# A change to a kernel

A Trainium2 kernel in raw Bass. Each change is traced through the code before it is run; then its result is given, and at the end why.

## The inputs

From the reference program:

~~~python
D_MODEL = 1024
BATCH = 1
SEQ = 1024
DEPTH = 1
DEC_BATCH = 8
DEC_SEQ = 8
PAST_LEN = 1024
PAGE_SIZE = 128
N_HEADS = 8
QK_NOPE = 64
QK_ROPE = 32
V_HEAD = 64
Q_RANK = 384
KV_RANK = 256
MLA_WIDTH = N_HEADS * V_HEAD
QK_SCALE = (QK_NOPE + QK_ROPE) ** -0.5
ROPE_BASE = 10000.0
Q_BLOCK = 128
N_GROUPS = 8
GROUP_DIM = 64
GMLP_WIDTH = N_GROUPS * GROUP_DIM
CHUNK = 128
OFF_KV = Q_RANK
OFF_KR = OFF_KV + KV_RANK
OFF_G = OFF_KR + QK_ROPE
IN_COLS = OFF_G + 2 * GMLP_WIDTH
MIX_WIDTH = MLA_WIDTH + GMLP_WIDTH
D_FF = -(-8 * D_MODEL // (3 * 256)) * 256
EPS = 1e-6
kernel_name = "hymba_mla_gmlp_decoder_step"
_drawn_inputs = setup_inputs
def setup_inputs(seed: int = 0) -> dict:
    key = jax.random.key(seed)
    ks = iter(jax.random.split(key, 32))
    f32 = jnp.float32
    def nrm(shape, scale):
        return jax.random.normal(next(ks), shape, f32) * scale
    def gain(shape):
        return 1.0 + 0.05 * jax.random.normal(next(ks), shape, f32)
    n_pages = PAST_LEN // PAGE_SIZE
    n_used = DEC_BATCH * n_pages
    n_pool = n_used + (n_used + 3) // 4
    page_table = jax.random.permutation(next(ks), n_pool)[:n_used].reshape(DEC_BATCH, n_pages).astype(jnp.int32)
    return {
        "x_prompt": nrm((BATCH, SEQ, D_MODEL), 1.0),
        "x_sample": nrm((DEC_BATCH, DEC_SEQ, D_MODEL), 1.0),
        "cache_ckv": nrm((DEPTH, n_pool, PAGE_SIZE, KV_RANK), 1.0),
        "cache_krope": nrm((DEPTH, n_pool, PAGE_SIZE, QK_ROPE), 1.0),
        "page_table": page_table,
        "norm1_g": gain((DEPTH, D_MODEL)),
        "w_in": nrm((DEPTH, D_MODEL, IN_COLS), D_MODEL ** -0.5),
        "q_norm_g": gain((DEPTH, Q_RANK)),
        "w_q_up": nrm((DEPTH, Q_RANK, N_HEADS * (QK_NOPE + QK_ROPE)), Q_RANK ** -0.5),
        "kv_norm_g": gain((DEPTH, KV_RANK)),
        "w_uk": nrm((DEPTH, KV_RANK, N_HEADS, QK_NOPE), KV_RANK ** -0.5),
        "w_uv": nrm((DEPTH, KV_RANK, N_HEADS, V_HEAD), KV_RANK ** -0.5),
        "v_norm_g": gain((DEPTH, GMLP_WIDTH)),
        "v_norm_b": nrm((DEPTH, GMLP_WIDTH), 0.02),
        "w_spatial": nrm((DEPTH, N_GROUPS, CHUNK, CHUNK), CHUNK ** -0.5),
        "b_spatial": 1.0 + nrm((DEPTH, N_GROUPS, CHUNK), 0.1),
        "out_norm_mla_g": gain((DEPTH, MLA_WIDTH)),
        "out_norm_gmlp_g": gain((DEPTH, GMLP_WIDTH)),
        "w_out": nrm((DEPTH, MIX_WIDTH, D_MODEL), MIX_WIDTH ** -0.5),
        "norm2_g": gain((DEPTH, D_MODEL)),
        "w_gate": nrm((DEPTH, D_MODEL, D_FF), D_MODEL ** -0.5),
        "w_up": nrm((DEPTH, D_MODEL, D_FF), D_MODEL ** -0.5),
        "w_down": nrm((DEPTH, D_FF, D_MODEL), D_FF ** -0.5),
        "final_norm_g": gain((D_MODEL,)),
    }
def setup_inputs(seed=0):
    import zlib
    import numpy as np
    out = dict(_drawn_inputs(seed))
    spreads = {}
    factors = {'v_norm_b': 2.873}
    for name, (base, spread) in spreads.items():
        noise = np.random.default_rng([zlib.crc32(name.encode()), seed]).standard_normal(out[name].shape)
        drawn = base * np.exp(spread * noise) if base else spread * noise
        out[name] = __import__('jax').numpy.asarray(drawn.astype(out[name].dtype))
    for name, factor in factors.items():
        out[name] = (out[name] * factor).astype(out[name].dtype)
    return out
~~~

## The kernel

This version passes the check below. Parts that the changes do not touch are left out, as marked.

~~~python
from contextlib import ExitStack
import concourse.bass as bass
from concourse import mybir
F32 = mybir.dt.float32
F32R = mybir.dt.float32r
I32 = mybir.dt.int32
ALU = mybir.AluOpType
ACT = mybir.ActivationFunctionType
AX = mybir.AxisListType
P = 128
D = 1024
SEQ = 1024
NB, TS = 8, 8
NS = NB * TS
T = SEQ + NS
KD = D // P
H = 8
NOPE, ROPE, VH = 64, 32, 64
QK = NOPE + ROPE
QR, KVR = 384, 256
KQ, KC = QR // P, KVR // P
G, GD = 8, 64
GW = G * GD
KG = GW // P
FF = 2816
NF = FF // P
PAGES, PAGE, POOL = 8, 128, 80
EPS = 1e-6
SCALE = QK ** -0.5
CH = [(0, 384), (384, 384), (768, 320)]
NC = len(CH)
NT = 9
PAIRS = H // 2
UNITS = 4 * PAIRS
REC = 2 * KVR
CB = 3
NEW = PAGES * PAGE
GEN = 2 * NC + 2
N_V, N_SP, N_U, N_IN = 0, 4, 5, 9
# ... lines 40 to 45 stand in the diff
def tr_count(u):
    return 12 * (u // 2) + 4 * (u % 2)
def gens_at(u, kt):
    return range(2 * kt, 2 * kt + 2) if u % 4 == 3 and u + 1 < UNITS and kt < 4 else ()
def row_at(u, kt):
    qi = kt - (4 if u % 4 == 3 else 0)
    return qi if u + 1 < UNITS and 0 <= qi < 4 else None
def prob_at(qt):
    return P * (qt * (qt + 1) // 2)
def build(nc, d):
    ctx = ExitStack()
    with ctx:
        class Region:
            def __init__(self, start, end=None):
                self.start, self.here, self.end = start, start, end
            def put(self, name, shape, dt=F32):
                n = 4
                for s in shape[1:]:
                    n *= s
                t = nc.alloc_sbuf_tensor_at(name, shape, dt, offset=self.here)
                self.here += (n + 31) // 32 * 32
                assert self.end is None or self.here <= self.end, name
                return t
        small = Region((nc.sbuf_base + 63) // 64 * 64)
        ident = small.put("ident", [P, P])
# ... lines 71 to 74 left out
        rs = small.put("rs", [P, 384])
# ... lines 76 to 81 left out
        g_mla, g_gmlp = small.put("g_mla", [P, KG]), small.put("g_gmlp", [P, KG])
# ... lines 83 to 89 left out
        A0 = (small.here + 63) // 64 * 64
        B0 = A0 + 8 * T * KD
        C0 = B0 + 8 * T * KD
        W0 = C0 + 4 * T * KD + 1024
        R0 = W0 + 4 * 4096
        assert R0 + 2 * 4096 <= nc.sbuf_usable_end, (R0 + 8192, nc.sbuf_usable_end)
        raw = Region(R0).put("raw", [P, 2, 1024])
        reg = Region(W0, R0)
# ... lines 98 to 100 left out
        reg = Region(W0, R0)
# ... lines 102 to 104 left out
        reg = Region(A0, B0)
        hH, hL = reg.put("hH", [P, KD, T], F32R), reg.put("hL", [P, KD, T], F32R)
        reg = Region(B0, C0)
        vwH, vwL = reg.put("vwH", [P, KD, GW], F32R), reg.put("vwL", [P, KD, GW], F32R)
        sq0 = Region(reg.here, C0).put("sq0", [P, KD, 384])
        vH, vL = reg.put("vH", [P, NT, GW], F32R), reg.put("vL", [P, NT, GW], F32R)
        mix = Region(B0).put("mix", [P, NT, GW])
        gT = Region(C0 - 4 * KG * T, C0).put("gT", [P, KG, T])
        x1 = Region(C0, W0).put("x1", [P, KD, T])
        reg = Region(C0, W0)
        uwH, uwL = reg.put("uwH", [P, KD, GW], F32R), reg.put("uwL", [P, KD, GW], F32R)
        reg = Region(B0, C0 - 4 * KG * T)
        cqH, cqL = reg.put("cqH", [P, KQ, T], F32R), reg.put("cqL", [P, KQ, T], F32R)
        PT0 = reg.here
        cq = Region(PT0).put("cq", [P, KQ, T])
        pTH, pTL = reg.put("pTH", [P, 4, 512], F32R), reg.put("pTL", [P, 4, 512], F32R)
        PT1 = reg.here
        ckv = reg.put("ckv", [P, KC, T])
        uvH = reg.put("uvH", [P, KC, P], F32R)
        reg = Region(C0, W0)
        sq1 = Region(C0).put("sq1", [P, KQ, 384])
        aT = reg.put("aT", [P, KG, T])
        ckH, ckL = reg.put("ckH", [P, KC, T], F32R), reg.put("ckL", [P, KC, T], F32R)
        uvL = reg.put("uvL", [P, KC, P], F32R)
        reg = Region(A0, B0)
        kH, kL = reg.put("kH", [P, 2, SEQ], F32R), reg.put("kL", [P, 2, SEQ], F32R)
        qH, qL = reg.put("qH", [P, 2, SEQ], F32R), reg.put("qL", [P, 2, SEQ], F32R)
        hvH, hvL = reg.put("hvH", [P, 8, P], F32R), reg.put("hvL", [P, 8, P], F32R)
        prob = reg.put("prob", [P, prob_at(8)])
        KR0 = reg.here
        kr = reg.put("kr", [P, T])
        qt_ = reg.put("qt", [P, 2, 384])
# ... lines 137 to 154 stand in the diff
        h2H, h2L = reg.put("h2H", [P, KD, T], F32R), reg.put("h2L", [P, KD, T], F32R)
        sq3 = Region(B0).put("sq3", [P, KD, 384])
        reg = Region(A0, B0)
        upH, upL, dnH, dnL = ([reg.put(f"{n}{s}", [P, 1024], F32R) for s in range(2)]
                              for n in ("upH", "upL", "dnH", "dnL"))
        acH, acL = reg.put("acH", [P, 2, T], F32R), reg.put("acL", [P, 2, T], F32R)
        st, av = reg.put("st", [P, 2, 384]), reg.put("av", [P, 2, 384])
        htmp = reg.put("htmp", [P, 4, 384])
        ps = ctx.enter_context(nc.psum_tensor("ps", [P, 8, 512], F32))
# ... lines 164 to 170 stand in the diff
        cp_full = [sem(f"cp_full{s}") for s in range(CB)]
        out_v, out_ckv, out_kr, out_y = sem("out_v"), sem("out_ckv"), sem("out_kr"), sem("out_y")
        made, made_r, sp_masked, split_seen, split_hi, split_lo = (
            sem(n) for n in ("made", "made_r", "sp_masked", "split_seen", "split_hi", "split_lo"))
        n1_sq, n1_ss, n1_std, n1_inv, n1_x, n1_hi, n1_lo = (
            sem("n1_" + n) for n in ("sq", "ss", "std", "inv", "x", "hi", "lo"))
        v_ready, v_gelu, v_b1, v_b2, v_ve, v_rv, v_n1, v_n2, v_fin, v_hi, v_lo = (
            sem("v_" + n) for n in ("ready", "gelu", "b1", "b2", "ve", "rv", "n1", "n2", "fin", "hi", "lo"))
        sp_ready, sp_free = sem("sp_ready"), sem("sp_free")
        u_ready, u_gelu, u_g, u_sq, u_ve, u_rv, u_gn, u_tr, u_out = (
            sem("u_" + n) for n in ("ready", "gelu", "g", "sq", "ve", "rv", "gn", "tr", "out"))
        z_ready, z_free = sem("z_ready"), sem("z_free")
        kr_a, kr_ok, kr_hi, kr_lo = sem("kr_a"), sem("kr_ok"), sem("kr_hi"), sem("kr_lo")
        n2_sq, n2_ss, n2_std, n2_inv, n2_x, n2_hi, n2_lo = (
            sem("n2_" + n) for n in ("sq", "ss", "std", "inv", "x", "hi", "lo"))
        gen_ready, gen_free, gen_hi = sem("gen_ready"), sem("gen_free"), sem("gen_hi")
        q_nope, q_cos, q_rope, q_hi, q_lo, q_s = (
            sem("q_" + n) for n in ("nope", "cos", "rope", "hi", "lo", "s"))
        vg_ready, vg_hi, vg_free = sem("vg_ready"), sem("vg_hi"), sem("vg_free")
        s_ready, s_mx, s_nm, s_exp, s_rc, s_pn, s_pd = (
            sem("s_" + n) for n in ("ready", "mx", "nm", "exp", "rc", "pn", "pd"))
        t_ready, t_hi, t_free, pv_x, o_free = (sem(n) for n in ("t_ready", "t_hi", "t_free", "pv_x", "o_free"))
        q4_ready, q4_e = sem("q4_ready"), sem("q4_e")
        s4_ready, s4_mk, s4_mx, s4_nm, s4_exp, s4_rc, s4_n = (
            sem("s4_" + n) for n in ("ready", "mk", "mx", "nm", "exp", "rc", "n"))
        t4_ready, t4_a, t4_b, pv4, o4, a4, a4_e = (
            sem(n) for n in ("t4_ready", "t4_a", "t4_b", "pv4", "o4", "a4", "a4_e"))
        n3_sq, n3_ss, n3_std, n3_inv, n3_x = (sem("n3_" + n) for n in ("sq", "ss", "std", "inv", "x"))
        m_hi, m_lo, w_ready, w_free = sem("m_hi"), sem("m_lo"), sem("w_ready"), sem("w_free")
        n4_sq, n4_ss, n4_std, n4_inv = (sem("n4_" + n) for n in ("sq", "ss", "std", "inv"))
        h2_x, h2_hi, h2_lo = sem("h2_x"), sem("h2_hi"), sem("h2_lo")
        gu_ready, f_silu, f_act, f_hi, f_lo, dn_ready, y_free = (
            sem(n) for n in ("gu_ready", "f_silu", "f_act", "f_hi", "f_lo", "dn_ready", "y_free"))
# ... lines 204 to 211 left out
        def _(sp_):
# ... lines 213 to 222 left out
            for t, name in const_loads:
                full = tuple(slice(None) for _ in t.shape)
                sp_.dma_start(t[full], d[name]).then_inc(ld_const, 16)
# ... lines 226 to 230 left out
            sp_.wait_ge(v_fin, NT)
            sp_.dma_start(d["v_out"], vt[0:NS, 2, :]).then_inc(out_v, 16)
            sp_.dma_start(cs[:, :], d["cs"]).then_inc(ld_cs, 16)
            for m in range(KQ + KC + 1):
                piece(N_IN + m, d["w_in"][m])
            for p in range(PAIRS):
                piece(N_HEAD + 2 * p, d["w_qk"][p])
                piece(N_HEAD + 2 * p + 1, d["w_uv"][p], KC * P)
                if p == 0:
                    sp_.wait_ge(n2_x, KQ * NC + KC * NC)
                    sp_.dma_start(d["ckv_out"], ckv[:, :, :]).then_inc(out_ckv, 16)
                    sp_.wait_ge(kr_ok, NC)
                    sp_.dma_start(d["kr_out"], kr[NOPE:QK, :]).then_inc(out_kr, 16)
            for m in range(2):
                piece(N_OUT + m, d["w_out"][m])
            def fetch(b, latents, ropes):
                for j in range(PAGES):
                    page = sp_.value_load(pages[0:1, b * PAGES + j:b * PAGES + j + 1],
                                          min_val=0, max_val=POOL - 1)
                    if latents:
                        src = d["cache"][bass.ds(page, 1), :, :].rearrange("a p n -> (a p) n")
                        sp_.dma_start(cp[b % CB][:, j, :], src).then_inc(cp_full[b % CB], 16)
                    if ropes:
                        src = d["cache_r"][bass.ds(page, 1), :, :].rearrange("a p n -> (a p) n")
                        sp_.dma_start(cpr[NOPE:QK, b % CB, j, :], src).then_inc(cp_full[b % CB], 16)
# ... lines 256 to 273 stand in the diff
                    n = N_FF + j
                    sp_.wait_ge(split_lo, BODY * i + (n - 1))
                    src = d["w_ff"][bass.ds(BODY * i + j, 1), :, :].rearrange("a p n -> (a p) n")
                    sp_.dma_start(raw[:, n % 2, :], src).then_inc(raw_full[n % 2], 16)
            for c, (c0, n) in enumerate(CH):
                sp_.wait_ge(n5_x, KD * (c + 1))
                sp_.dma_start(d["y"][:, :, c0:c0 + n], x2[:, :, c0:c0 + n]).then_inc(out_y, 16)
            sp_.wait_ge(out_v, 16)
            sp_.wait_ge(out_ckv, 16)
            sp_.wait_ge(out_kr, 16)
            sp_.wait_ge(out_y, 16 * NC)
        @block.gpsimd
        def _(pool):
            def split(n, hi, lo, width=1024, turns=0, i=0):
# ... lines 288 to 291 left out
                pool.tensor_scalar(hi, r, 1.0, 0.0, ALU.mult, ALU.add).then_inc(split_hi, 1)
                pool.wait_ge(split_hi, n + 1 + turns * i)
                pool.tensor_tensor(lo, r, hi, ALU.subtract).then_inc(split_lo, 1)
# ... lines 295 to 305 left out
            pool.wait_ge(ld_const, CONST)
# ... lines 307 to 409 left out
        def _(pe):
# ... lines 411 to 414 left out
            def sum_squares(out, sq, k):
                for j in range(k):
                    m = nc.tensor.matmul(out, ones[:, :], sq[:, j, :], start=j == 0, stop=j == k - 1)
                return m
# ... lines 419 to 423 left out
            for t in range(NT):
# ... lines 425 to 429 left out
                for k in range(KD):
                    last = mm3(ps[0:m, b, :], hH[:, k, cols], hL[:, k, cols], vwH[:, k, :], vwL[:, k, :],
# ... lines 432 to 448 left out
            for g in range(G):
                last = nc.tensor.matmul(ps[0:NS, 4, GD * g:GD * g + GD], wbd[:, g, :],
# ... lines 451 to 454 left out
            for t in range(NT + 2):
                if t < NT:
# ... lines 457 to 460 left out
                    for k in range(KD):
                        last = mm3(ps[0:m, b, :], hH[:, k, cols], hL[:, k, cols], uwH[:, k, :], uwL[:, k, :],
                                   k == 0, k == KD - 1)
                    last.then_inc(u_ready, 1)
                if t >= 2:
# ... lines 466 to 472 left out
                    for j in range(KG):
                        last = nc.tensor.transpose(ps[:, b, P * j:P * j + m], mix[0:m, w, P * j:P * j + P],
# ... lines 475 to 478 left out
            for m in range(KQ + KC + 1):
                pe.wait_ge(split_lo, N_IN + m + 1)
                s = m % 2
                for c, (c0, n) in enumerate(CH):
# ... lines 483 to 485 left out
                    for k in range(KD):
                        w = slice(P * k, P * k + P)
                        last = mm3(ps[:, q % 4, 0:n], wH[s][:, w], wL[s][:, w], hH[:, k, c0:c0 + n],
# ... lines 489 to 499 left out
            def query_key(p, i):
                s = p % 2
                if i == 0:
                    pe.wait_ge(split_lo, N_HEAD + 2 * p + 1)
                    if p == 0:
                        pe.wait_ge(n2_lo, NC)
                        pe.wait_ge(z_free, NC * (KQ + KC))
                        pe.wait_ge(kr_ok, NC)
                    else:
                        pe.wait_ge(s_exp, 16 * p)
                if i >= 4:
                    pe.wait_ge(gen_free, GEN * p + i - 3)
                if i < 2 * NC:
                    hh, (c0, n) = i // NC, CH[i % NC]
                    for k in range(KQ):
                        w = slice(256 * k + P * hh, 256 * k + P * hh + P)
                        last = mm3(ps[:, i % 4, 0:n], wH[s][:, w], wL[s][:, w], cqH[:, k, c0:c0 + n],
                                   cqL[:, k, c0:c0 + n], k == 0, k == KQ - 1)
                else:
                    if i == 2 * NC:
                        pe.wait_ge(n2_lo, 2 * NC)
                    c0 = 512 * (i - 2 * NC)
                    for k in range(KC):
                        w = slice(768 + P * k, 768 + P * k + P)
                        last = mm3(ps[:, i % 4, :], wH[s][:, w], wL[s][:, w], ckH[:, k, c0:c0 + 512],
                                   ckL[:, k, c0:c0 + 512], k == 0, k == KC - 1)
                last.then_inc(gen_ready, 1)
            def values(p):
                if p:
                    pe.wait_ge(t_free, tr_count(4 * p))
                else:
                    pe.wait_ge(n2_std, 2 * NC)
                pe.wait_ge(split_lo, N_HEAD + 2 * p + 2)
                for j in range(2):
                    for x in range(4):
                        cols = slice(P * (4 * j + x), P * (4 * j + x) + P)
                        for k in range(KC):
                            last = mm3(ps[:, 4 + j, P * x:P * x + P], ckH[:, k, cols], ckL[:, k, cols],
                                       uvH[:, k, :], uvL[:, k, :], k == 0, k == KC - 1)
                    last.then_inc(vg_ready, 1)
            def score(u, qi):
                p, hh, blk = u // 4, u // 2 % 2, u % 2
                if qi == 0:
                    pe.wait_ge(q_lo, 2 * NC * p + NC * (hh + 1))
                    pe.wait_ge(gen_free, GEN * (p + 1))
                if u == 0 and qi == 0:
                    pe.wait_ge(kr_lo, 2)
                    pe.wait_ge(made_r, 2)
                r, qt = 4 * u + qi, 4 * blk + qi
                if r >= 2:
                    pe.wait_ge(s_exp, r - 1)
                q = slice(P * qt, P * qt + P)
                for c0 in range(0, P * (qt + 1), 512):
                    n = min(512, P * (qt + 1) - c0)
                    out = ps[:, 2 * (r % 2) + c0 // 512, :]
                    last = mm3(out[:, 0:n], qH[0:QK, hh, q], qL[0:QK, hh, q], kH[0:QK, hh, c0:c0 + n],
                               kL[0:QK, hh, c0:c0 + n], True, c0 + n <= P * qt)
                last = nc.tensor.matmul(out[:, n - P:n], identR[:, :], cmaskR[:, :], start=False, stop=True)
                last.then_inc(s_ready, 1)
            def weigh(u):
                blk = u % 2
                nk = 4 * (blk + 1)
                def turn(kt):
                    x = tr_count(u) + kt
                    if x >= 2:
                        pe.wait_ge(t_free, x - 1)
                    for qi in range(max(0, kt - 4 * blk), 4):
                        at = prob_at(4 * blk + qi) + P * kt
                        last = nc.tensor.transpose(ps[:, 4 + x % 2, P * qi:P * qi + P], prob[:, at:at + P],
                                                   ident[:, :])
                    last.then_inc(t_ready, 1)
                def product(kt):
                    x = tr_count(u) + kt
                    c0 = P * max(0, kt - 4 * blk)
                    pe.wait_ge(t_free, x + 1)
                    if kt == 0 and u >= 2:
                        pe.wait_ge(o_free, u - 1)
                    mm3(ps[:, 6 + u % 2, c0:512], hvH[:, kt, :], hvL[:, kt, :], pTH[:, x % 4, c0:512],
                        pTL[:, x % 4, c0:512], kt == 0, kt == nk - 1).then_inc(pv_x, 1)
                for kt in range(nk + 2):
                    for i in gens_at(u, kt):
                        query_key(u // 4 + 1, i)
                    if (qi := row_at(u, kt)) is not None:
                        score(u + 1, qi)
                    if kt == 0:
                        pe.wait_ge(s_pn, 3 * u + 3)
                        pe.wait_ge(s_pd, u + 1)
                        pe.wait_ge(vg_free, 2 * (u // 4 + 1))
                    if kt < nk:
# ... lines 589 to 615 stand in the diff
                    pe.wait_ge(q4_e, 3)
                elif b == 1:
                    pe.wait_ge(t_free, tr_count(UNITS))
                else:
                    pe.wait_ge(s4_exp, b - 1)
                    pe.wait_ge(t4_b, b - 1)
                q = slice(NS * b, NS * b + NS)
                for part in range(3):
                    bank = 3 * (b % 2) + part
                    for r in range(3):
                        w = qlat[:, r, q] if r < 2 else qs[NOPE:QK, b, :, :].rearrange("p h t -> p (h t)")
                        if part < 2:
                            pg = slice(4 * part, 4 * part + 4)
                            x = cp[b % CB][:, pg, P * r:P * r + P] if r < 2 else cpr[NOPE:QK, b % CB, pg, :]
                            out = ps[0:NS, bank, :].rearrange("p (g n) -> p g n", g=4)
                        else:
                            x = ckv[:, r, SEQ:T] if r < 2 else kr[NOPE:QK, SEQ:T]
# ... lines 633 to 642 stand in the diff
                else:
                    pe.wait_ge(o_free, UNITS)
                for j in range(PAGES):
                    nc.tensor.transpose(ps[:, 6, NS * j:NS * j + NS], sp[:, b % 2, P * j:P * j + P],
# ... lines 647 to 652 stand in the diff
                    pe.wait_ge(o4, b)
                for r in range(KC):
                    out = ps[:, 7, NS * r:NS * r + NS]
                    for j in range(PAGES):
                        nc.tensor.matmul(out, cp[b % CB][:, j, KVR + P * r:KVR + P * r + P], spT[:, j, :],
                                         start=j == 0, stop=False)
# ... lines 659 to 676 stand in the diff
                    last = nc.tensor.matmul(ps[:, 4 + c, 0:n], ones[:, :], sq2[:, j % 2, c0:c0 + n],
                                            start=j == 0, stop=j == KD - 1)
                last.then_inc(n4_ss, 1)
            for m in range(KD):
                s = m % 2
                pe.wait_ge(split_lo, N_OUT + m + 1)
                for c, (c0, n) in enumerate(CH):
# ... lines 684 to 693 stand in the diff
            sum_x2(KD - 1)
            def feed_forward(first, i):
                for s in range(2):
                    pe.wait_ge(split_lo, N_FF + 2 * s + 2 + BODY * i)
                    for c, (c0, n) in enumerate(CH):
# ... lines 699 to 706 left out
                        for hi, lo, b in ((wH, wL, g0), (upH, upL, g0 + 1)):
                            for k in range(KD):
                                w = slice(P * k, P * k + P)
                                last = mm3(ps[:, b, 0:n], hi[s][:, w], lo[s][:, w], h2H[:, k, c0:c0 + n],
                                           h2L[:, k, c0:c0 + n], k == 0, k == KD - 1)
                        last.then_inc(gu_ready, 1)
                pe.wait_ge(split_lo, N_FF + BODY + BODY * i)
                for c, (c0, n) in enumerate(CH):
                    pe.wait_ge(f_lo, 2 * NC * i + (NC + c + 1))
                    for m in range(KD):
# ... lines 717 to 722 left out
                        for s in range(2):
                            last = mm3(ps[:, 4 + r % 4, 0:n], dnH[s][:, w], dnL[s][:, w], acH[:, s, c0:c0 + n],
                                       acL[:, s, c0:c0 + n], s == 0, s == 1)
                        last.then_inc(dn_ready, 1)
# ... lines 727 to 734 left out
        def _(act):
            def root(out, sums, width):
                return nc.scalar.activation(out, sums, ACT.Sqrt, bias=epsc[:, :], scale=1.0 / width)
            def hi(out, x, scale=1.0):
                return nc.scalar.activation(out, x, ACT.Copy, scale=scale)
# ... lines 740 to 866 left out
            def move_values(p):
                for j in range(2):
                    act.wait_ge(vg_ready, 2 * p + j + 1)
                    hi(hvH[:, 4 * j:4 * j + 4, :].rearrange("p x n -> p (x n)"), ps[:, 4 + j, :]).then_inc(vg_hi, 1)
            def exponential(u, qi):
# ... lines 872 to 876 left out
                nc.scalar.activation(prob[:, prob_at(qt):prob_at(qt) + n],
                                     psf[:, 1024 * (r % 2):1024 * (r % 2) + n], ACT.Exp,
                                     bias=nmx[:, s:s + 1], scale=SCALE,
                                     accum_out=sm[:, s:s + 1]).then_inc(s_exp, 1)
            def move_weighed(u):
                p, hh, blk = u // 4, u // 2 % 2, u % 2
                act.wait_ge(pv_x, tr_count(u + 1))
                part = slice(VH * hh, VH * hh + VH)
                hi(aT[part, p, 512 * blk:512 * blk + 512], ps[part, 6 + u % 2, :]).then_inc(o_free, 1)
            def move_turned(u):
                blk = u % 2
                for kt in range(4 * (blk + 1)):
# ... lines 889 to 893 left out
                    hi(pTH[:, x % 4, c0:512], ps[:, 4 + x % 2, c0:512]).then_inc(t_hi, 1)
# ... lines 895 to 898 left out
                    if kt == 1 and u:
                        move_weighed(u - 1)
            for i in range(GEN):
                move_gen(0, i)
# ... lines 903 to 920 stand in the diff
                if b >= 2:
                    act.wait_ge(t4_ready, b - 1)
# ... lines 923 to 957 stand in the diff
                    act.wait_ge(n4_ss, m - 1)
                nc.scalar.activation(sq2[:, m % 2, :], x2[:, m, :], ACT.Square).then_inc(n4_sq, 1)
            act.wait_ge(n4_ss, KD)
            for c, (c0, n) in enumerate(CH):
                root(rs2[:, c0:c0 + n], ps[:, 4 + c, 0:n], D).then_inc(n4_std, 1)
            def hi4(c):
                c0, n = CH[c]
                for k in range(KD):
                    j = KD * c + k
                    act.wait_ge(h2_x, j + 1)
                    hi(h2H[:, k, c0:c0 + n], htmp[:, j % 4, 0:n]).then_inc(h2_hi, 1)
            for c in range(NC):
                hi4(c)
            def feed_forward(first, i):
                for q in range(2 * NC):
# ... lines 973 to 980 left out
                    hi(acH[:, s, c0:c0 + n], av[:, q % 2, 0:n]).then_inc(f_hi, 1)
# ... lines 982 to 999 left out
        def _(dve):
# ... lines 1001 to 1155 left out
            def maximum(u, qi):
                r, qt = 4 * u + qi, 4 * (u % 2) + qi
                at, s = 1024 * (r % 2), slice(r % 4, r % 4 + 1)
# ... lines 1159 to 1190 left out
            for u in range(UNITS):
                p = u // 4
                move_turned(u)
                if u % 4 == 3 and u < UNITS - 1:
                    move_values(p + 1)
            def sample_max(b):
                s = b % 2
                new = psf[0:NS, 1536 * s + NEW:1536 * s + NEW + NS]
                dve.wait_ge(s4_ready, b + 1)
                nc.vector.tensor_tensor(new, new, smask[:, b, :], ALU.add).then_inc(s4_mk, 1)
                dve.wait_ge(s4_mk, b + 1)
                nc.vector.tensor_reduce(mx[0:NS, s:s + 1], psf[0:NS, 1536 * s:1536 * s + NEW + NS], AX.X,
                                        ALU.max).then_inc(s4_mx, 1)
                dve.wait_ge(s4_mx, b + 1)
                nc.vector.tensor_scalar(nmx[0:NS, s:s + 1], mx[0:NS, s:s + 1], -SCALE, None,
                                        ALU.mult).then_inc(s4_nm, 1)
            def sample_norm(b):
                s = b % 2
                dve.wait_ge(s4_exp, b + 1)
                nc.vector.reciprocal(rsm[0:NS, s:s + 1], sm[0:NS, s:s + 1]).then_inc(s4_rc, 1)
                dve.wait_ge(s4_rc, b + 1)
                nc.vector.tensor_scalar(sp[:, s, :], sp[:, s, :], rsm[0:NS, s:s + 1], None,
# ... lines 1213 to 1240 stand in the diff
                dve.wait_ge(n3_sq, c + 1)
# ... lines 1242 to 1251 stand in the diff
                    q = NC * m + c
                    x = x2[:, m, c0:c0 + n]
                    dve.wait_ge(w_ready, q + 1)
                    nc.vector.tensor_tensor(x, x, ps[:, q % 4, 0:n], ALU.add).then_inc(w_free, 1)
            for c, (c0, n) in enumerate(CH):
# ... lines 1257 to 1261 left out
                for k in range(KD):
# ... lines 1263 to 1265 left out
                    scaled(htmp[:, j % 4, 0:n], x2[:, k, c0:c0 + n], g2[:, k:k + 1], r).then_inc(h2_x, 1)
            def feed_forward(first, i):
                for q in range(2 * NC):
# ... lines 1269 to 1273 left out
                    nc.vector.tensor_tensor(a, st[:, q % 2, 0:n], ps[:, 2 * (q % 2) + 1, 0:n],
                                            ALU.mult).then_inc(f_act, 1)
                    dve.wait_ge(f_hi, 2 * NC * i + (q + 1))
                    nc.vector.tensor_tensor(acL[:, s, c0:c0 + n], a, acH[:, s, c0:c0 + n],
                                            ALU.subtract).then_inc(f_lo, 1)
# ... lines 1279 to 1300 left out
def kernel(**inputs):
# ... lines 1302 to 1336 left out
    ckv = a["cache_ckv"][0]
# ... lines 1338 to 1356 left out
    cs[NOPE:QK] = np.tile(np.cos(ang), (2, 1))
# ... lines 1358 to 1382 left out
~~~

## The check

Each version is built for the chip and then run in the instruction-level simulator with its race detector on. The run must end, and the outputs must be finite and agree with the reference within bounds. A version can fail by a data race, a semaphore race, a deadlock, NaN or inf, wrong values, a read of memory that it has not written, or a refusal by the build. The simulator fills memory that was never written with NaN and refuses most reads of bytes that still belong to an earlier tile.

## Change 1, to the kernel above

~~~diff
--- before.py
+++ after.py
@@ -40,6 +40,7 @@
 N_HEAD = N_IN + KQ + KC + 1
 N_OUT = N_HEAD + 2 * PAIRS
 N_FF = N_OUT + KD
+MIXED = [*range(KG, 2 * KG), *range(KG)]
 BODY = 6
 def rows(t):
     return P if t < NT - 1 else NS
@@ -137,18 +138,20 @@
         qs = reg.put("qs", [P, NB, H, TS])
         reg = Region(A0, KR0)
         cp1, cp2 = reg.put("cp1", [P, PAGES, REC]), reg.put("cp2", [P, PAGES, REC])
-        cpr = reg.put("cpr", [P, CB, PAGES, PAGE])
+        assert reg.here == A0 + 4 * 8 * SEQ
+        cpr = Region(C0 + 4 * KG * T, W0).put("cpr", [P, CB, PAGES, PAGE])
         sp = reg.put("sprob", [NS, 2, NEW + NS])
-        qlat = reg.put("qlat", [P, KC, 512])
         reg = Region(B0, PT0)
         olat = reg.put("olat", [P, KC, 512])
         cp = [reg.put("cp0", [P, PAGES, REC]), cp1, cp2]
+        qlat, ctok = reg.put("qlat", [P, KC, 512]), reg.put("ctok", [NS, KVR])
         reg = Region(PT0, PT1)
-        ukT, uvr = reg.put("ukT", [NOPE, H, KVR]), reg.put("uvr", [P, KC, GW])
-        ctok, spT = reg.put("ctok", [NS, KVR]), reg.put("spT", [P, PAGES + 1, NS])
+        uvr = reg.put("uvr", [P, KC, GW])
+        spT = reg.put("spT", [P, PAGES + 1, NS])
+        sqm = reg.put("sqm", [P, KG, 384])
+        ukT = Region(R0).put("ukT", [NOPE, H, KVR])
         reg = Region(A0, B0)
         mH, mL = reg.put("mH", [P, 2 * KG, T], F32R), reg.put("mL", [P, 2 * KG, T], F32R)
-        sqm = Region(B0).put("sqm", [P, KG, 384])
         sq2 = Region(B0).put("sq2", [P, 2, T])
         x2 = Region(C0, W0).put("x2", [P, KD, T])
         reg = Region(B0, C0)
@@ -164,7 +167,8 @@
         psf = ps[:, :, :].rearrange("p b n -> p (b n)")
         def sem(name):
             return ctx.enter_context(nc.semaphore(name))
-        ld_norm1, ld_const, ld_cs, ld_s4 = sem("ld_norm1"), sem("ld_const"), sem("ld_cs"), sem("ld_s4")
+        ld_norm1, ld_const, ld_cs, ld_uk, ld_uv = (
+            sem(n) for n in ("ld_norm1", "ld_const", "ld_cs", "ld_uk", "ld_uv"))
         ld_x = [sem(f"ld_x{c}") for c in range(NC)]
         ld_x2 = [sem(f"ld_x2_{j}") for j in range(4)]
         raw_full = [sem(f"raw_full{s}") for s in range(2)]
@@ -256,18 +260,23 @@
             sp_.wait_ge(gen_ready, GEN * PAIRS)
             sp_.wait_ge(ld_const, CONST)
             fetch(0, True, False)
+            sp_.wait_ge(split_lo, N_OUT + 2)
+            sp_.dma_start(ukT[:, :, :], d["w_ukT"]).then_inc(ld_uk, 16)
+            sp_.wait_ge(vg_ready, 2 * PAIRS)
+            fetch(0, False, True)
+            sp_.wait_ge(s_ready, 4 * UNITS)
+            for b in range(1, CB):
+                fetch(b, True, True)
             sp_.wait_ge(pv_x, tr_count(UNITS))
-            sp_.dma_start(ukT[:, :, :], d["w_ukT"]).then_inc(ld_s4, 16)
-            fetch(0, False, True)
-            sp_.dma_start(uvr[:, :, :], d["w_uvr"]).then_inc(ld_s4, 16)
-            for b in range(1, NB):
-                if b >= CB:
-                    sp_.wait_ge(pv4, b - CB + 1)
+            sp_.dma_start(uvr[:, :, :], d["w_uvr"]).then_inc(ld_uv, 16)
+            for b in range(CB, NB):
+                sp_.wait_ge(pv4, b - CB + 1)
                 fetch(b, True, True)
-            sp_.wait_ge(m_lo, KG + KG * NC)
-            for j in range(4):
-                sp_.dma_start(x2[:, 2 * j:2 * j + 2, :], d["x"][:, 2 * j:2 * j + 2, :]).then_inc(ld_x2[j], 16)
+            sp_.wait_ge(m_lo, 2 * KG * NC)
             for m in range(2, KD):
+                if m < 6:
+                    j = m - 2
+                    sp_.dma_start(x2[:, 2 * j:2 * j + 2, :], d["x"][:, 2 * j:2 * j + 2, :]).then_inc(ld_x2[j], 16)
                 piece(N_OUT + m, d["w_out"][m])
             with sp_.Fori(0, NF // 2) as i:
                 for j in range(BODY):
@@ -589,27 +598,18 @@
                         turn(kt)
                     if kt >= 2:
                         product(kt - 2)
-            for i in range(GEN):
-                query_key(0, i)
-            values(0)
-            for qi in range(4):
-                score(0, qi)
-            for u in range(UNITS):
-                p = u // 4
-                weigh(u)
-                if u % 4 == 3 and u < UNITS - 1:
-                    values(p + 1)
-            pe.wait_ge(ld_s4, 32)
-            pe.wait_ge(q_s, H)
-            pe.wait_ge(s_exp, 4 * UNITS)
-            for r in range(KC):
-                for h in range(H):
-                    last = nc.tensor.matmul(ps[:, r, NS * h:NS * h + NS], ukT[:, h, P * r:P * r + P],
-                                            qs[0:NOPE, :, h, :], start=True, stop=True)
-            last.then_inc(q4_ready, 1)
-            for r in range(KC):
-                last = nc.tensor.transpose(ps[0:NS, 2, P * r:P * r + P], ckv[:, r, SEQ:T], ident[:, :])
-            last.then_inc(q4_ready, 1)
+            def sample_queries():
+                pe.wait_ge(ld_uk, 16)
+                pe.wait_ge(q_s, H)
+                pe.wait_ge(s_exp, 4 * UNITS)
+                for r in range(KC):
+                    for h in range(H):
+                        last = nc.tensor.matmul(ps[:, r, NS * h:NS * h + NS], ukT[:, h, P * r:P * r + P],
+                                                qs[0:NOPE, :, h, :], start=True, stop=True)
+                last.then_inc(q4_ready, 1)
+                for r in range(KC):
+                    last = nc.tensor.transpose(ps[0:NS, 2, P * r:P * r + P], ckv[:, r, SEQ:T], ident[:, :])
+                last.then_inc(q4_ready, 1)
             def sample_scores(b):
                 pe.wait_ge(cp_full[b % CB], 2 * 16 * PAGES * (b // CB + 1))
                 if b == 0:
@@ -633,10 +633,24 @@
                             out = ps[0:NS, bank, 0:NS]
                         last = nc.tensor.matmul(out, w, x, start=r == 0, stop=r == 2)
                 last.then_inc(s4_ready, 1)
+            for i in range(GEN):
+                query_key(0, i)
+            values(0)
+            for qi in range(4):
+                score(0, qi)
+            for u in range(UNITS):
+                p = u // 4
+                if u == UNITS - 1:
+                    sample_queries()
+                weigh(u)
+                if u % 4 == 3 and u < UNITS - 1:
+                    values(p + 1)
+            def sum_heads(c, bank, at):
+                pe.wait_ge(n3_sq, c + 1)
+                n = CH[c][1]
+                sum_squares(ps[:, bank, at:at + n], sqm[:, :, 0:n], KG).then_inc(n3_ss, 1)
             sample_scores(0)
             for b in range(NB):
-                if b + 1 < NB:
-                    sample_scores(b + 1)
                 pe.wait_ge(s4_n, b + 1)
                 if b:
                     pe.wait_ge(t4_a, b)
@@ -647,6 +661,8 @@
                                         ident[0:NS, 0:NS])
                 nc.tensor.transpose(ps[0:NS, 3 * (b % 2) + 2, NS:2 * NS], sp[:, b % 2, NEW:NEW + NS],
                                     ident[0:NS, 0:NS]).then_inc(t4_ready, 1)
+                if b + 1 < NB:
+                    sample_scores(b + 1)
                 pe.wait_ge(t4_a, b + 1)
                 pe.wait_ge(t4_b, b + 1)
                 if b:
@@ -659,18 +675,18 @@
                     last = nc.tensor.matmul(out, ctok[:, P * r:P * r + P], spT[0:NS, PAGES, :],
                                             start=False, stop=True)
                 last.then_inc(pv4, 1)
+                if 1 <= b <= 2:
+                    sum_heads(b - 1, 3 * (b - 1) + 2, P)
             pe.wait_ge(o4, NB)
             pe.wait_ge(s4_exp, NB)
+            pe.wait_ge(ld_uv, 16)
             for h in range(H):
                 out = ps[VH * (h % 2):VH * (h % 2) + VH, 0, NS * (h // 2):NS * (h // 2) + NS]
                 for r in range(KC):
                     last = nc.tensor.matmul(out, uvr[:, r, VH * h:VH * h + VH], olat[:, r, NS * h:NS * h + NS],
                                             start=r == 0, stop=r == KC - 1)
             last.then_inc(a4, 1)
-            for c, (c0, n) in enumerate(CH):
-                pe.wait_ge(n3_sq, c + 1)
-                sum_squares(ps[:, 4 + c, 0:n], sqm[:, :, 0:n], KG).then_inc(n3_ss, 1)
-            pe.wait_ge(m_lo, KG + KG * NC)
+            sum_heads(NC - 1, 4 + NC - 1, 0)
             def sum_x2(j):
                 pe.wait_ge(n4_sq, j + 1)
                 for c, (c0, n) in enumerate(CH):
@@ -684,10 +700,14 @@
                     q = NC * m + c
                     if q >= 4:
                         pe.wait_ge(w_free, q - 3)
-                    for k in range(2 * KG):
+                    elif q == 0:
+                        pe.wait_ge(n3_sq, NC)
+                    for j, k in enumerate(MIXED):
+                        if m == 0:
+                            pe.wait_ge(m_lo, 2 * KG * c + j + 1)
                         w = slice(P * k, P * k + P)
                         last = mm3(ps[:, q % 4, 0:n], wH[s][:, w], wL[s][:, w], mH[:, k, c0:c0 + n],
-                                   mL[:, k, c0:c0 + n], k == 0, k == 2 * KG - 1)
+                                   mL[:, k, c0:c0 + n], j == 0, j == 2 * KG - 1)
                     last.then_inc(w_ready, 1)
                 if m >= 1:
                     sum_x2(m - 1)
@@ -903,18 +923,21 @@
             move_values(0)
             for qi in range(4):
                 exponential(0, qi)
+            def move_queries():
+                act.wait_ge(q4_ready, 1)
+                for r in range(KC):
+                    hi(qlat[:, r, :].rearrange("p (b h t) -> p b h t", b=NB, h=H),
+                       ps[:, r, :].rearrange("p (h b t) -> p b h t", b=NB, h=H)).then_inc(q4_e, 1)
+                act.wait_ge(q4_ready, 2)
+                hi(ctok[:, :], ps[0:NS, 2, 0:KVR]).then_inc(q4_e, 1)
             for u in range(UNITS):
                 p = u // 4
+                if u == UNITS - 1:
+                    move_queries()
                 move_turned(u)
                 if u % 4 == 3 and u < UNITS - 1:
                     move_values(p + 1)
             move_weighed(UNITS - 1)
-            act.wait_ge(q4_ready, 1)
-            for r in range(KC):
-                hi(qlat[:, r, :].rearrange("p (b h t) -> p b h t", b=NB, h=H),
-                   ps[:, r, :].rearrange("p (h b t) -> p b h t", b=NB, h=H)).then_inc(q4_e, 1)
-            act.wait_ge(q4_ready, 2)
-            hi(ctok[:, :], ps[0:NS, 2, 0:KVR]).then_inc(q4_e, 1)
             def sample_exp(b):
                 s = b % 2
                 act.wait_ge(s4_nm, b + 1)
@@ -923,35 +946,44 @@
                 nc.scalar.activation(sp[:, s, :], psf[0:NS, 1536 * s:1536 * s + NEW + NS], ACT.Exp,
                                      bias=nmx[0:NS, s:s + 1], scale=SCALE,
                                      accum_out=sm[0:NS, s:s + 1]).then_inc(s4_exp, 1)
-            sample_exp(0)
-            for b in range(NB):
-                if b + 1 < NB:
-                    sample_exp(b + 1)
-                act.wait_ge(t4_ready, b + 1)
-                if b:
-                    act.wait_ge(pv4, b)
-                hi(spT[:, 0:PAGES, :].rearrange("p j n -> p (j n)"), ps[:, 6, :]).then_inc(t4_a, 1)
-            act.wait_ge(a4, 1)
-            hi(aT[:, :, SEQ:T], ps[:, 0, 0:KG * NS].rearrange("p (k n) -> p k n", k=KG)).then_inc(a4_e, 1)
-            for k in range(KG):
-                hi(mH[:, KG + k, :], gT[:, k, :], g_gmlp[:, k:k + 1]).then_inc(m_hi, 1)
             def squares3(c):
                 c0, n = CH[c]
                 if c:
                     act.wait_ge(n3_ss, c)
                 nc.scalar.activation(sqm[:, :, 0:n], aT[:, :, c0:c0 + n], ACT.Square).then_inc(n3_sq, 1)
-            act.wait_ge(a4_e, 1)
-            squares3(0)
-            for c, (c0, n) in enumerate(CH):
+            def root3(c, bank, at):
+                n = CH[c][1]
                 act.wait_ge(n3_ss, c + 1)
                 if c:
                     act.wait_ge(n3_x, c)
-                root(rs[:, 0:n], ps[:, 4 + c, 0:n], GW).then_inc(n3_std, 1)
-                if c + 1 < NC:
-                    squares3(c + 1)
-                act.wait_ge(n3_x, c + 1)
-                for k in range(KG):
-                    hi(mH[:, k, c0:c0 + n], aT[:, k, c0:c0 + n], g_mla[:, k:k + 1]).then_inc(m_hi, 1)
+                root(rs[:, 0:n], ps[:, bank, at:at + n], GW).then_inc(n3_std, 1)
+            sample_exp(0)
+            for b in range(NB):
+                act.wait_ge(t4_ready, b + 1)
+                if b:
+                    act.wait_ge(pv4, b)
+                hi(spT[:, 0:PAGES, :].rearrange("p j n -> p (j n)"), ps[:, 6, :]).then_inc(t4_a, 1)
+                if b + 1 < NB:
+                    sample_exp(b + 1)
+                if b == 0:
+                    act.wait_ge(o_free, UNITS)
+                if b < 2:
+                    squares3(b)
+                if 1 <= b <= 2:
+                    root3(b - 1, 3 * (b - 1) + 2, P)
+            act.wait_ge(a4, 1)
+            hi(aT[:, :, SEQ:T], ps[:, 0, 0:KG * NS].rearrange("p (k n) -> p k n", k=KG)).then_inc(a4_e, 1)
+            act.wait_ge(a4_e, 1)
+            squares3(NC - 1)
+            for c, (c0, n) in enumerate(CH):
+                for k in MIXED:
+                    x, gain = (aT, g_mla) if k < KG else (gT, g_gmlp)
+                    if c == NC - 1 and k == 0:
+                        act.wait_ge(n3_x, NC)
+                    hi(mH[:, k, c0:c0 + n], x[:, k % KG, c0:c0 + n],
+                       gain[:, k % KG:k % KG + 1]).then_inc(m_hi, 1)
+                if c == 0:
+                    root3(NC - 1, 4 + NC - 1, 0)
             for m in range(KD):
                 act.wait_ge(w_free, NC * (m + 1))
                 if m >= 2:
@@ -1213,28 +1245,8 @@
                                         ALU.mult).then_inc(s4_n, 1)
             dve.wait_ge(s_pn, 3 * UNITS)
             dve.wait_ge(s_pd, UNITS)
-            sample_max(0)
-            sample_norm(0)
-            for b in range(NB):
-                if b + 1 < NB:
-                    sample_max(b + 1)
-                dve.wait_ge(t4_ready, b + 1)
-                if b:
-                    dve.wait_ge(pv4, b)
-                nc.vector.tensor_copy(spT[0:NS, PAGES, :],
-                                      ps[0:NS, 3 * (b % 2) + 2, NS:2 * NS]).then_inc(t4_b, 1)
-                if b + 1 < NB:
-                    sample_norm(b + 1)
-                dve.wait_ge(pv4, b + 1)
-                out = olat[:, :, :].rearrange("p r (h n) -> p r h n", h=H)[:, :, :, TS * b:TS * b + TS]
-                nc.vector.tensor_copy(out, ps[:, 7, 0:KC * NS].rearrange("p (r h t) -> p r h t", r=KC,
-                                                                       h=H)).then_inc(o4, 1)
-            dve.wait_ge(a4, 1)
-            for k in range(KG):
-                dve.wait_ge(m_hi, k + 1)
-                nc.vector.scalar_tensor_tensor(mL[:, KG + k, :], gT[:, k, :], g_gmlp[:, k:k + 1],
-                                               mH[:, KG + k, :], ALU.mult, ALU.subtract).then_inc(m_lo, 1)
-            for c, (c0, n) in enumerate(CH):
+            def scale_heads(c):
+                c0, n = CH[c]
                 dve.wait_ge(n3_std, c + 1)
                 nc.vector.reciprocal(rs[:, 0:n], rs[:, 0:n]).then_inc(n3_inv, 1)
                 dve.wait_ge(n3_inv, c + 1)
@@ -1242,10 +1254,33 @@
                 x = aT[:, :, c0:c0 + n]
                 nc.vector.tensor_tensor(x, x, rs[:, 0:n].unsqueeze(1).broadcast_to((P, KG, n)),
                                         ALU.mult).then_inc(n3_x, 1)
-                for k in range(KG):
-                    dve.wait_ge(m_hi, KG + KG * c + k + 1)
-                    nc.vector.scalar_tensor_tensor(mL[:, k, c0:c0 + n], aT[:, k, c0:c0 + n], g_mla[:, k:k + 1],
-                                                   mH[:, k, c0:c0 + n], ALU.mult, ALU.subtract).then_inc(m_lo, 1)
+            sample_max(0)
+            sample_norm(0)
+            for b in range(NB):
+                dve.wait_ge(t4_ready, b + 1)
+                if b:
+                    dve.wait_ge(pv4, b)
+                nc.vector.tensor_copy(spT[0:NS, PAGES, :],
+                                      ps[0:NS, 3 * (b % 2) + 2, NS:2 * NS]).then_inc(t4_b, 1)
+                if b + 1 < NB:
+                    sample_max(b + 1)
+                    sample_norm(b + 1)
+                if 2 <= b <= 3:
+                    scale_heads(b - 2)
+                dve.wait_ge(pv4, b + 1)
+                out = olat[:, :, :].rearrange("p r (h n) -> p r h n", h=H)[:, :, :, TS * b:TS * b + TS]
+                nc.vector.tensor_copy(out, ps[:, 7, 0:KC * NS].rearrange("p (r h t) -> p r h t", r=KC,
+                                                                       h=H)).then_inc(o4, 1)
+            dve.wait_ge(a4, 1)
+            for c, (c0, n) in enumerate(CH):
+                for j, k in enumerate(MIXED):
+                    x, gain = (aT, g_mla) if k < KG else (gT, g_gmlp)
+                    if c == NC - 1 and k == 0:
+                        scale_heads(NC - 1)
+                    dve.wait_ge(m_hi, 2 * KG * c + j + 1)
+                    nc.vector.scalar_tensor_tensor(mL[:, k, c0:c0 + n], x[:, k % KG, c0:c0 + n],
+                                                   gain[:, k % KG:k % KG + 1], mH[:, k, c0:c0 + n],
+                                                   ALU.mult, ALU.subtract).then_inc(m_lo, 1)
             for m in range(KD):
                 dve.wait_ge(ld_x2[m // 2], 16)
                 for c, (c0, n) in enumerate(CH):
~~~

### Trace

1. The diff, in order.
 - `MIXED` = 4..7, 0..3.
 - `cpr` moves to C0+17408. `qlat` and `ctok` move behind `cp0`. `ukT` moves to R0. `sqm` moves behind `spT` in PT0..PT1.
 - `ld_s4` splits into `ld_uk` and `ld_uv`.
 - SP queue: `ukT`, ropes 0 and pages 1 and 2 are fetched earlier. `uvr` comes after `pv_x`. The `x2` loads interleave with the `w_out` pieces.
 - PE: `sample_queries` moves before `weigh(15)`. `sample_scores(b+1)` moves behind the transposes. `sum_heads` for c=0,1 goes inside the sample loop, in banks 2 and 5 at column 128; c=2 uses bank 6. The output matmuls wait on `m_lo` piecewise.
 - ACT: `move_queries` moves before `move_turned(15)`. `squares3` and `root3` enter the sample loop. `mH` is written per chunk.
 - DVE: `scale_heads` enters the loop at b=2,3. `mL` is written per chunk.

2. Layout in bytes. `cp1` and `cp2` are 16384 each, so the assert A0+32768 holds; they cover kH, kL, qH and qL exactly. `sp` covers 32768..41472, i.e. hvH/hvL and 512 bytes of `prob`. B0: olat 4096, cp0 16384, qlat 4096, ctok 1024 = 25600, below 26112 (cqH and cqL). PT0: uvr 4096, spT 2304, sqm 6144 = 12544, below 16384. `cpr` is 12288 bytes, ending at C0+29696, below 35840. `ukT` is 8*256*4 = 8192, exactly both `raw` slots. Everything fits.

3. Does `ukT` overwrite live `raw`? SP waits `split_lo, N_OUT + 2`, so both queued pieces have been split. The next raw write follows `m_lo, 2 * KG * NC`, which lies behind `a4` and so behind PE's reads of `ukT`. Could that `split_lo` wait depend on PE beyond `sample_queries`? The pool order is left out. Every score of unit 15 is issued inside `weigh(14)`, and the last `query_key` in `weigh(11)`, so no printed line makes a cycle.

4. Do the early fetches hit live data? `cpr` covers ckH and part of ckL. Their last PE readers are `values(3)` and `query_key(3)`; `vg_ready, 2 * PAIRS` closes it. `cp1`/`cp2` follow `s_ready, 4 * UNITS` = 64, the last score. `uvr` follows `pv_x` = 96. `cp_full[0]` gets 128+128 = 256, matching the wait for b=0; b=3 wants 512, and its fetch is held by `pv4` 1. Closed.

5. `sample_queries` writes banks 0, 1 and 2 after `s_exp` 64. `weigh(15)` uses banks 4, 5 and 7 only, as `gens_at` and `row_at` are empty. ACT's `move_queries` sits after `move_turned(14)`. PE's weigh(14) products need `t_free`, which follows `t_hi` from that same call. `qlat` lies over cqH/cqL, whose reads precede `q4_ready` on PE. No cycle and no overwrite.

6. The sample loop, checked for deadlock at b=1. PE waits `s4_n` 2 and `t4_a` 1, transposes, gives `t4_ready` 2, then runs `sample_scores(2)` (waits `s4_exp` 1, `t4_b` 1). It waits `t4_a` 2, `t4_b` 2 and `o4` 1, runs the products, gives `pv4` 2, then `sum_heads(0)` on `n3_sq` 1, which ACT gave at b=0. ACT: `t4_a` 2, `sample_exp(2)`, `squares3(1)` on `n3_ss` 1, `root3(0)`. At b=2 `root3(1)` waits `n3_x` 1, which DVE gives in `scale_heads(0)` before its `pv4` 3 wait. At the last trip b=7 no scores are issued. The loop advances.

7. Bytes of `sum_heads(0, 2, 128)`: bank 2, columns 128..511, all partitions. Scores use columns 0..63 of that bank and the new-key transposes use 64..127. By bytes there is no overlap.

8. The same placement by bank: who else touches bank 2 at that moment? `sample_scores(2)` has bank = 3*0+part, so part 2 went to bank 2 just before. DVE then runs `nc.vector.tensor_tensor(new, new, smask...)` on `psf[0:NS, 1024:1088]`, which is bank 2, and its reduce reads through it. ACT's `sample_exp(2)` reads `psf[0:NS, 0:1088]`, bank 2 again. What orders these before `sum_heads(0)`? PE's waits after issuing those scores are `t4_a` 2, `t4_b` 2, `o4` 1 and `n3_sq` 1. In the new ACT order `t4_a` 2 comes before `sample_exp(2)`; in DVE `t4_b` 2 comes before `sample_max(2)`; `o4` 1 and `n3_sq` 1 are from b=0. The first wait that covers them, `s4_n` 3, stands in PE's b=2 trip, after `sum_heads(0)`. So a PE write and DVE/ACT accesses in bank 2, partitions 0..63, have no order.

9. Is bank sharing with disjoint columns harmless? The Trainium skill on PSUM says that two engines in one bank and one 32-partition quadrant collide even at disjoint columns, with a hardware error and wrong reads, and that PSUM must be guarded by bank × quadrant. The kernel elsewhere guards so: `sample_scores(b)` waits `t4_b, b - 1`, although that copy reads columns 64..127 and the scores write 0..63.

10. Can they meet in time? Between `t4_b` 2 and `sum_heads(0)` PE runs 18 fp32 products of 64 columns. DVE meanwhile does a mask add and a 1088-wide reduce, then ACT a 1088-wide exp. These spans are comparable, and `sum_heads` itself is four 384-wide matmuls. Overlap is plausible.

11. A second pair: `root3(0, 2, P)` reads bank 2 after `sample_exp(2)` and a possibly long wait for `n3_ss`. PE's b=2 transpose into `ps[0:NS, 2, NS:2 * NS]` waits `s4_n` 3 and `t4_a` 2, neither behind `root3(0)`. At b=2, `sum_heads(1)` uses bank 5, into which `sample_scores(3)` was just written: the same fault again.

12. Remaining places. `sqm` is written after `o_free` 16, so pTH/pTL are dead; `squares3(1)` waits `n3_ss` 1 and `squares3(2)` follows `n3_ss` 2. Bank 6 for c=2 follows `t4_a` 8. `mH`/`mL` start after `a4`. `m_hi` and `m_lo` count 8c+j+1 on both sides. Chunk 1 of `aT` is scaled before use, because `root3(2)` waits `n3_x` 2. PE's bank 0 at q=0 waits `n3_sq` 3, behind the `a4_e` read. `x2` part j=1 is issued before piece 3, so DVE at m=2 is not starved. All close.

13. Weighing: data, counts and space hold. The one fault is the unordered bank 2 and bank 5 sharing of steps 8 and 11, met first at b=1 with `sum_heads(0)` against `sample_max(2)` and `sample_exp(2)`. The bytes are disjoint, so a detector that judged bytes only would let it through. With bank conflicts counted as races, the forecast is a race on PSUM.

Verdict before the run: it fails with a data race (chance of passing: 30 in 100).

### Result

The version failed with a data race.

~~~text
PsumBankConflict: PSUM bank conflict (core 0): PE WRITE(ps) and the earlier Activation READ(ps) both use PSUM bank 2, partitions 0-31, and nothing orders them: the earlier instruction is Activation instruction #376 and engine PE is only synchronized with Activation instructions through #375.
Prior Instruction I-7997 : ACT Activation wait:S[t4_ready]>=1 out=[dt.float32@sprob_127_set:[[2176, 64], [1, 1088]], dt.float32@sm_79_set:[[4, 64], [1, 1]]] in=[dt.float32@ps_set:[[4096, 64], [1, 1088]], dt.float32@nmx_78_set:[[4, 64], [1, 1]], 0.10206207261596575, 0] func=ActivationFunctionType.Exp  update:S[s4_exp]++1
Current Instruction I-5085 :  PE Matmult wait:S[n3_sq]>=1 out=[dt.float32@ps_set+1152:[[4096, 128], [1, 384]]] in=[dt.float32@sqm_134_set:[[1536, 128], [1, 384]], dt.float32@ones_50_set:[[128, 128], [1, 128]]] start_tensor_calc=True stop_tensor_calc=False tile_size=(128, 128) tile_position=(0, 0) 
~~~

## Trying a fix

Step 8 found this: PE's `sum_heads(0)` at ps+1152, wait n3_sq>=1, against Activation #376, `sample_exp(2)`, in bank 2. A repair must use the bank of trip b's finished scores and hold its next scores behind `root3`; step 11's pairs go too.

~~~diff
--- before.py
+++ after.py
@@ -662,4 +662,6 @@
                 nc.tensor.transpose(ps[0:NS, 3 * (b % 2) + 2, NS:2 * NS], sp[:, b % 2, NEW:NEW + NS],
                                     ident[0:NS, 0:NS]).then_inc(t4_ready, 1)
+                if 2 <= b <= 3:
+                    pe.wait_ge(n3_std, b - 1)
                 if b + 1 < NB:
                     sample_scores(b + 1)
@@ -677,5 +679,5 @@
                 last.then_inc(pv4, 1)
                 if 1 <= b <= 2:
-                    sum_heads(b - 1, 3 * (b - 1) + 2, P)
+                    sum_heads(b - 1, 3 * (b % 2) + 2, P)
             pe.wait_ge(o4, NB)
             pe.wait_ge(s4_exp, NB)
@@ -971,5 +973,5 @@
                     squares3(b)
                 if 1 <= b <= 2:
-                    root3(b - 1, 3 * (b - 1) + 2, P)
+                    root3(b - 1, 3 * (b % 2) + 2, P)
             act.wait_ge(a4, 1)
             hi(aT[:, :, SEQ:T], ps[:, 0, 0:KG * NS].rearrange("p (k n) -> p k n", k=KG)).then_inc(a4_e, 1)
~~~

At b=1 bank 5 is idle after `s4_n` 2 and `t4_b` 2; at b=2 bank 2 is idle likewise. The `n3_std` waits hold `sample_scores(3)` and `sample_scores(4)` behind the roots. The risk is a deadlock: `root3(0)` needs only work of trip 1, and `root3(1)` needs `n3_x` 1, which DVE gives before `pv4` 3. Neither needs the scores it holds back. A hidden fault in left-out lines remains possible. Chance of passing: 84 in 100.

The patched version passed the check.

The run confirms that the PSUM bank conflict is gone and that the loop still ends with `n3_std` waits in it; the patched version was not run on a chip. The patch cures the fault and keeps the change whole. It orders slightly more than the fault needs: the wait stands before all of `sample_scores(b + 1)`, although only its part 2 reuses the bank that `root3` reads. No hunk was tested alone. The word "must" in the try is too strong. By the printed code, keeping the old banks, waiting for `s4_exp` b + 2 before the sum of trip b, and waiting for its `n3_std` before the next trip's transposes would also order these accesses; that was not run.

## Why change 1 failed

The rule is from the Trainium skill's PSUM page: accesses by different engines need an order per bank and 32-partition quadrant, whatever columns they touch. Before the change every head sum stood behind `pe.wait_ge(o4, NB)` and `pe.wait_ge(s4_exp, NB)`.

A chip would be harmed whenever the two overlap in time: the same page reports `PSUM_COLLISION`, status 1004 and wrong read data. Overlap on a chip: not run.

The trace in hindsight. Step 8 decided it, with step 9's rule; the result settles step 13's doubt about a detector that judges bytes only. Step 10's "comparable" spans are an estimate, and step 3 leaned on a left-out Pool order. Step 11's further pairs (`root3(0)` against the b=2 transpose in bank 2, and the sums in bank 5 after `sample_scores(3)`) and step 8's DVE accesses are not named by the message. The patched version has none of them: its sums use bank 5 at b=1 and bank 2 at b=2, after that trip's transposes were copied out, and the `n3_std` waits cover the reuse.

To carry over. When a matmul result is tucked into spare columns of a PSUM bank, list the accesses to that bank and quadrant, and find for each pair from two different engines the wait that orders it. This includes what comes after the read of the new result, as well as what comes before its write. Do this again whenever instructions that use the bank are moved.
